# A change to a kernel

A Trainium2 kernel in raw Bass. Each change is traced through the code before it is run; then its result is given, and at the end why.

## The inputs

From the reference program:

~~~python
D_MODEL = 1024
BATCH = 1
SEQ = 256
DEPTH = 2
CTX_LEN = 256
GRID_W = 64
HEAD_DIM = 64
N_GROUPS = 4
GROUP_W = D_MODEL // N_GROUPS
MIX_W = N_GROUPS * GROUP_W
HEADS_PER_GROUP = GROUP_W // HEAD_DIM
CHUNK = 128
DIFF_D = HEAD_DIM // 2
NA_ROWS = 8
NA_COLS = 16
NA_QCOLS = 16
NA_KCOLS = 32
N_EXPERTS = 16
EXPERT_FF = D_MODEL
CAPACITY_FACTOR = 2
ROPE_BASE = 10000.0
EPS = 1e-6
DIFF_Q_BLOCK = 128
A_END = 2 * GROUP_W
B_END = A_END + GROUP_W
C_END = B_END + 3 * GROUP_W
IN_W = C_END + 3 * GROUP_W
N_MIXERS = 2
N_LRU_LAYERS = (DEPTH + 1) // 2
N_POOL_LAYERS = DEPTH // 2
D_FF = 11 * D_MODEL // 4
D_RNN = 5 * D_MODEL // 4
LRU_HEADS = 16
LRU_HEAD_DIM = D_RNN // LRU_HEADS
CONV_WIDTH = 4
LRU_C = 8.0
POOL_WINDOWS = (2, 4, 8, 16)
POOL_GROUPS = len(POOL_WINDOWS)
POOL_GROUP_DIM = D_MODEL // POOL_GROUPS
PLE_DIM = 256
RMS_EPS = 1e-6
_drawn_inputs = setup_inputs
def setup_inputs(seed=0):
    out = dict(first_inputs(seed))
    for name, value in second_inputs(seed + 1).items():
        if name != "x":
            out[name + "_2"] = value
    return out
def setup_inputs(seed=0):
    import zlib
    import numpy as np
    out = dict(_drawn_inputs(seed))
    spreads = {}
    factors = {'norm1_g': 5.895,
     'norm2_g': 5.801,
     'head_out_g': 4.436,
     'sgu_b': 199.858,
     'diff_qn_g': 8.0,
     'diff_kn_g': 8.0,
     'diff_lambda': 3.467,
     'na_qn_g': 8.0,
     'na_kn_g': 8.0,
     'na_rpb': 8.0,
     'lru_conv_b_2': 167.872,
     'lru_b_a_2': 200.0,
     'lru_b_x_2': 200.0,
     'pool_b_2': 56.217,
     'ple_norm_2': 194.432,
     'ffn1_norm_2': 8.0,
     'mix_norm_2': 5.462,
     'lru_w_a_2': 41.592,
     'lru_w_x_2': 23.392,
     'lru_a_param_2': 37.936,
     'pool_scale_2': 6.268,
     'ffn2_norm_2': 8.0,
     'lru_w_in_2': 8.0,
     'lru_conv_w_2': 8.0,
     'lru_w_out_2': 8.0,
     'ple_w_gate_2': 2.841}
    for name, (base, spread) in spreads.items():
        noise = np.random.default_rng([zlib.crc32(name.encode()), seed]).standard_normal(out[name].shape)
        drawn = base * np.exp(spread * noise) if base else spread * noise
        out[name] = jnp.asarray(drawn.astype(out[name].dtype))
    for name, factor in factors.items():
        out[name] = (out[name] * factor).astype(out[name].dtype)
    return out
~~~

## The kernel

This version passes the check below. Parts that the changes do not touch are left out, as marked.

~~~python
from contextlib import ExitStack
import math
import numpy as np
import concourse.bass as bass
from concourse import mybir
F32 = mybir.dt.float32
F32R = mybir.dt.float32r
BF16 = mybir.dt.bfloat16
ALU = mybir.AluOpType
ACT = mybir.ActivationFunctionType
AX = mybir.AxisListType.X
P = 128
D = 1024
KT = D // P
N = 256
# ... lines 16 to 18 left out
HEADS, HEAD = 4, 64
GROUP = HEADS * HEAD
# ... lines 21 to 47 left out
CONST = {"ident": P, "slot_row": CAP, "slot_col": 1, "band_c": P // DIFF, "band_d": P // HEAD, "cos": 4 * DIFF, "sin": 4 * DIFF}
# ... lines 49 to 53 left out
    for key, width in parts.items():
# ... lines 55 to 85 left out
def before(name, layer):
    return COUNTS[name] * layer
# ... lines 88 to 100 left out
def build(nc, dram, out_t):
    ctx = ExitStack()
    with ctx:
# ... lines 104 to 106 left out
        def sem(name):
            if name not in sems:
                sems[name] = ctx.enter_context(nc.semaphore(name))
            return sems[name]
# ... lines 111 to 130 left out
        mean_w = bass.AP(mean_col[:, :].tensor, mean_col[:, :].offset, [list(mean_col[:, :].ap[0]), [0, P]])
# ... lines 132 to 135 left out
        ps = ctx.enter_context(nc.psum_tensor("ps", [P, 8, 512], F32))
        def part(lo, hi):
# ... lines 138 to 146 stand in the diff
        fourier_in = part(12288, 13312).rearrange("p (c f) -> p c f", c=2)
        w_t = part(12288, 13312).rearrange("p (b k f) -> p b k f", b=2, k=4)
# ... lines 149 to 161 left out
        def biases(q, h):
            at = rel_bias[:, q, h, :]
            none = 2048 + columns(ATT, "no_bias").start
            return bass.AP(at.tensor, at.offset, [list(at.ap[0]), [none - N * (HEADS * q + h), 2], [1, N]])
        y_sq = att[:, columns(ATT, "cos_n").start:columns(ATT, "sin_n").stop]
# ... lines 167 to 208 left out
        ident = const[:, columns(CONST, "ident")]
# ... lines 210 to 246 left out
        chunk_at = {}
        loads, halved = [], []
        def stream(key, *chunks):
            chunk_at[key] = len(loads)
            for dmas, floats in chunks:
                loads.append(dmas)
                halved.append(floats)
        PLAIN, HALVED = (1, 0), (1, SLOT)
        for l in range(LAYERS):
            if l == 0:
                stream(("ada", 0), *[PLAIN] * 4)
            stream(("w_in", l), HALVED, HALVED, HALVED, (2, SLOT), (1, KT * GROUP))
            if l == 0:
                for step in range(1, 5):
                    stream(("ada", step), *[PLAIN] * 4)
            stream(("w_out", l), HALVED, HALVED)
# ... lines 263 to 284 left out
        parts_of = [2 if n >= chunk_at["ffn", 0] and f else 1 for n, f in enumerate(halved)]
        for l in range(LAYERS):
            for c in range(2):
                parts_of[chunk_at["w_in", l] + c] = 2
        parts_of[chunk_at["w_out", 1] + 1] = 2
# ... lines 290 to 302 stand in the diff
                slot_free.append(0)
                rest_free.append(0)
# ... lines 305 to 307 left out
            slot_of.append(slots[0])
            rest_of.append(slots[-1])
            slot_free.append(last_user.get(slots[0], -1) + 1)
            rest_free.append(last_user.get(slots[-1], -1) + 1)
# ... lines 312 to 318 left out
        def loaded(eng, n, j=0):
            if n in home_of:
                eng.wait_ge(sem("homes_loaded"), 16 * sum(len(a) for a in HOME_PIECES))
                return
# ... lines 323 to 337 stand in the diff
                dve.tensor_tensor(rest, slot(n)[:, at], lead, ALU.subtract).then_inc(sem("chunk_halved"), 1)
        def units(l):
# ... lines 340 to 344 left out
        def _(sp):
            loaded = sem("setup_loaded")
            sp.dma_start(cond_in[:, :, :], dram["cond_t"]).then_inc(loaded, 16)
            sp.dma_start(x_res[:, :, :], dram["tokens"]).then_inc(loaded, 16)
            sp.dma_start(vec1[:, :, :], dram["vec1"]).then_inc(loaded, 16)
            sp.dma_start(const[:, :], dram["const"]).then_inc(loaded, 16)
# ... lines 351 to 358 left out
            def tables(n):
# ... lines 360 to 362 left out
                loaded_tables.append(n)
# ... lines 364 to 368 left out
            def head_tables(l):
                if l > 0:
                    sp.wait_ge(sem("qk_ready"), 2 + before("qk_ready", l - 1))
                    sp.wait_ge(sem("sgu_done"), 1 + before("sgu_done", l - 1))
# ... lines 373 to 475 left out
        def _(pool):
            for l in range(LAYERS):
                if l == 0:
                    pool.wait_ge(sem("setup_loaded"), 16 * 4)
                pool.wait_ge(sem("qk_t_act"), 1 + before("qk_t_act", l))
                pool.wait_ge(sem("qk_t_dve"), 1 + before("qk_t_dve", l))
# ... lines 482 to 492 left out
                pool.wait_ge(sem("qk_t_act"), 3 + before("qk_t_act", l))
                pool.wait_ge(sem("qk_t_dve"), 3 + before("qk_t_dve", l))
# ... lines 495 to 541 left out
        def lead(act, d, gain):
            act.activation(h_lead[:, d, :], x_res[:, d, 0:N], ACT.Copy, scale=gain(d)).then_inc(sem("norm_led"), 1)
        def rest(dve, i, d, gain):
            dve.wait_ge(sem("norm_led"), KT * sum(in_halves(j) for j in range(i)) + d + 1)
# ... lines 546 to 637 left out
        def norm_tile(eng, i, k):
            eng.wait_ge(sem("norm_halved"), KT * sum(in_halves(j) for j in range(i)) + k + 1)
        SC = GROUP // P
# ... lines 641 to 650 left out
        def _(pe):
# ... lines 652 to 662 left out
            def stay_busy(bank, times):
                one = zeros[:, :]
                four = bass.AP(one.tensor, one.offset, [list(one.ap[0]), [0, 4], list(one.ap[1])])
                for _ in range(times):
                    pe.matmul(ps[:, bank, :], one, four, start=True, stop=True, skip_group_check=True)
# ... lines 668 to 674 stand in the diff
            def wide(bank, w, lo, both, start, stop):
                release(pe.matmul(ps[:, bank, :], w[0][:, lo:lo + P], both, start=start, stop=False, skip_group_check=True))
                return pe.matmul(ps[:, bank, 0:N], w[1][:, lo:lo + P], both[:, 0:N], start=False, stop=stop, skip_group_check=True)
            def chunk(n):
                loaded(pe, n)
            def ada_group(step):
                ada_products(step)
                ada_turn(step)
            def ada_products(step, pieces=range(KT // 2)):
                n = chunk_at["ada", step]
                if 0 in pieces:
                    pe.wait_ge(sem("cond_ready"), 2)
                    pe.wait_ge(sem("ada_mod"), step + 1)
                for k in (2 * i + half for i in pieces for half in range(2)):
                    if k % 2 == 0:
                        chunk(n + k // 2)
                    for j in range(4):
                        at = 2048 * (k % 2) + 512 * j
                        mm = pe.matmul(ps[32 * j:32 * j + 32, 7, :], cond[:, k, :], slot(n + k // 2)[:, at:at + 512],
                                       start=k == 0, stop=k == KT - 1)
                        if k == 0 and j == 0:
                            release(mm)
                    if k % 2:
                        mm.then_inc(weights_used, 1)
# ... lines 699 to 709 left out
            def first_ada_turn(half):
                pe.wait_ge(sem("ada_rows"), half + 1)
                for b in range(2):
                    own = slice(256 * half + P * b, 256 * half + P * b + P)
                    mm = pe.transpose(ps[:, 6, own], ada_rows[:, own], ident)
                mm.then_inc(sem("ada_turned"), 1)
            def ada_turn(step):
                pe.wait_ge(sem("ada_rows"), step + 2)
                for b in range(4):
                    mm = pe.transpose(ps[:, 7, P * b:P * b + P], ada_rows[:, P * b:P * b + P], ident)
                mm.then_inc(sem("ada_turned"), 1)
            def projection(l):
# ... lines 722 to 762 left out
                while j < len(jobs):
# ... lines 764 to 769 left out
                    for k in range(KT):
                        if t == 0 and k * parts_of[base + c] % KT == 0:
                            halved_chunk(base + c, k * parts_of[base + c] // KT)
# ... lines 773 to 779 left out
                    if c not in [a[0] for a in jobs[j:]]:
                        owed[0] += 1
# ... lines 782 to 813 stand in the diff
                pe.wait_ge(sem("rows_loaded"), 32 + before("rows_loaded", l))
                for h in range(HEADS):
                    v = gated[:, 0:tiles, GROUP + HEAD * h:GROUP + HEAD * h + HEAD]
# ... lines 817 to 819 left out
            def turn_qk(l, which):
                src = (qk_c, qk_d)[which]
                if which == 0:
                    for engine in ("act", "dve"):
                        pe.wait_ge(sem(f"proj_read_{engine}"), sum(j[4] == engine for j in proj_jobs(l)) + before(f"proj_read_{engine}", l))
                pe.wait_ge(sem("qk_ready"), which + 1 + before("qk_ready", l))
                for b in range(4):
                    for t in range(4 if l == 0 or b >= 2 else 2):
                        mm = pe.transpose(ps[:, b, P * t:P * t + P], src[:, t, P * b:P * b + P], ident)
# ... lines 829 to 831 left out
            def attention_c(l):
                todo = units(l)
                pe.wait_ge(sem("qk_t_act"), 2 + before("qk_t_act", l))
                pe.wait_ge(sem("qk_t_dve"), 2 + before("qk_t_dve", l))
                def scores(u):
                    q, h = todo[u]
# ... lines 838 to 845 stand in the diff
                                  qk_t[:, 2 + (2 * h + m) // 4, lo:lo + width], start=True, stop=True)\
# ... lines 847 to 868 stand in the diff
                    for j in range(tiles):
                        mm = pe.matmul(ps[:, 7, at:at + HEAD], w_t[:, u % 2, j, :],
                                       vals[:, lo // P + j, HEAD * h:HEAD * h + HEAD], start=j == 0, stop=j == tiles - 1)
                    mm.then_inc(sem("c_pv"), 1)
            def attention_d(l):
                todo = units(l)
                pe.wait_ge(sem("qk_t_act"), 4 + before("qk_t_act", l))
                pe.wait_ge(sem("qk_t_dve"), 4 + before("qk_t_dve", l))
# ... lines 877 to 887 left out
                def turn(u):
# ... lines 889 to 891 left out
                    for j in range(keys(todo[u][0])[1] // P):
                        mm = pe.transpose(ps[:, 4 + u % 2, P * j:P * j + P], expo[:, u % 4, P * j:P * j + P], ident)
                    mm.then_inc(sem("d_turned"), 1)
                turn(0)
                for u, (q, h) in enumerate(todo):
                    if u + 2 < len(todo):
                        scores(u + 2)
                    if l == 0 and u in ADA_UNITS:
                        i = ADA_UNITS.index(u)
                        ada_products(3 + i // 4, (i % 4,))
                    if l == 0 and u in (6, 13):
                        ada_turn(3 if u == 6 else 4)
# ... lines 904 to 915 left out
            def merge(l):
                tiles = 4 if l == 0 else 2
                width = P * tiles
                if l:
                    stay_busy(5, 5)
                for k in range(KT):
                    if k % 2 == 0:
                        if k and (l or k == 6):
                            stay_busy(5, (0, 2, 3, 4)[k // 2] if l else 6)
# ... lines 925 to 929 left out
                    for t in range(tiles):
                        mm = pe.transpose(ps[:, Y_BANKS[k], P * t:P * t + P], ycat[:, t, P * k:P * k + P], ident)
                    mm.then_inc(sem("y_turned"), 1)
                def mix_product(d, k):
                    at = 512 * k + P * (d % 4)
                    mm = exact(ps[:, MIX_BANKS[d], 0:width], half_cols(halves(chunk_at["w_out", l] + d // 4), at, at + P),
# ... lines 936 to 938 left out
                n = chunk_at["w_out", l]
# ... lines 940 to 944 left out
                for d in range(2, KT):
                    if d >= 6:
                        pe.wait_ge(sem("mix_added"), d - 5 + before("mix_added", l))
                    for k in range(KT):
                        if d == 4 and k * parts_of[n + 1] % KT == 0:
                            halved_chunk(n + 1, k * parts_of[n + 1] // KT)
# ... lines 951 to 954 left out
                        spread_shift(l)
                    if d == 5:
# ... lines 957 to 962 stand in the diff
                mm.then_inc(sem("logits"), 1)
            def spread_shift(l):
                pe.wait_ge(sem("logits"), 2 + before("logits", l))
                for s in range(2 if l == 0 else 1):
                    col = ident[0:2, s:s + 1]
                    row = bass.AP(col.tensor, col.offset, [list(col.ap[0]), [0, P]])
                    pe.matmul(ps[:, 7, EXPERTS * s:EXPERTS * s + EXPERTS], row, shift_rows, start=True, stop=True)
            def token_logits(l, batch):
# ... lines 971 to 976 left out
                if batch:
                    mm.then_inc(sem("logits"), 1)
            def sum_logits(l):
                pe.wait_ge(sem("logits"), 4 + before("logits", l))
# ... lines 981 to 983 left out
                mm.then_inc(sem("logits"), 1)
            def turn_tokens(l, j):
                half, t, bank = tokens_of(l, j)
                for k in range(4):
                    mm = pe.transpose(ps[:, bank, P * k:P * k + P], scaled_x(l, 4 * half + k)[:, P * t:P * t + P], ident)
                mm.then_inc(sem("h_turned"), 1)
            def token_means(l):
# ... lines 991 to 993 left out
                for t in range(4 if l == 0 else 2):
                    own, out = slice(P * t, P * t + P), ps[:, 7, 64 + t:65 + t]
# ... lines 996 to 1029 left out
            def gather_half(l, half):
# ... lines 1031 to 1037 left out
                for b in range(banks):
# ... lines 1039 to 1053 left out
                    if l == half == s == 0 and pair == 3:
                        pe.wait_ge(sem("ada_mod"), 7)
# ... lines 1056 to 1373 left out
            stay_busy(5, 38)
            pe.wait_ge(sem("setup_loaded"), 16 * 4)
            for l in range(LAYERS):
                norm_pe(pe, release, 2 * l)
                if l == 0:
                    first_ada_products(0, 0)
                    stay_busy(5, 6)
                    first_ada_products(0, 1)
                    stay_busy(5, 2)
                    first_ada_turn(0)
                    stay_busy(5, 9)
                else:
                    stay_busy(6, 4)
                projection(l)
                if l == 0:
                    pe.wait_ge(sem("tables_loaded"), 16 * 4)
# ... lines 1390 to 1398 stand in the diff
                pe.wait_ge(sem("c_out"), (4 if l == 0 else 2) + before("c_out", l))
                if l == 0:
                    ada_group(2)
# ... lines 1402 to 1415 left out
            stay_busy(7, 3)
            for j, d in enumerate(PLE_ORDER):
                pe.wait_ge(sem("norm_squares"), KT * LAST_NORM + j + 1)
                mm = pe.matmul(ps[:, mean_bank(LAST_NORM), 0:N], mean_w, squares(LAST_NORM)[:, d, :], start=j == 0, stop=j == KT - 1)
                if j == 4:
                    stay_busy(7, 4)
            mm.then_inc(sem("norm_mean"), 1)
        @block.scalar
        def _(act):
# ... lines 1425 to 1429 left out
            def ada_group(step):
                act.wait_ge(weights_used, chunk_at["ada", step] + 4)
                act.activation(ada_rows, ps[:, 7, :], ACT.Copy).then_inc(sem("ada_rows"), 1)
            def first_ada(half):
                act.wait_ge(weights_used, chunk_at["ada", 0] + 2 * half + 2)
                own = slice(256 * half, 256 * half + 256)
                act.activation(ada_rows[:, own], ps[:, 7, own], ACT.Copy).then_inc(sem("ada_rows"), 1)
            def projection(l, chunks, tiles=range(4)):
                for j, (c, t, lo, width, engine) in enumerate(proj_jobs(l)):
# ... lines 1439 to 1443 left out
                    elif c < 2:
                        ins = act.activation((qk_c, qk_d)[c][:, t, lo:lo + width], ps[:, j % 6, 0:width], ACT.Copy)
                    else:
                        tokens = 2 * N if l == 0 else N
                        ins = act.activation(fourier_in[:, t, 0:tokens], ps[:, j % 6, 0:tokens], ACT.Copy)
# ... lines 1449 to 1452 left out
            def qk_stats(l):
# ... lines 1454 to 1460 left out
                halve_lead(act, chunk_at["w_in", l] + 4)
# ... lines 1462 to 1464 left out
                for w in range(2):
                    act.activation(dst[:, :, w, :], src[:, :, 1 - w, :], ACT.Copy).then_inc(sem("c_swapped"), 1)
            def gate_stats(l):
# ... lines 1468 to 1470 left out
                act.activation(sq_v[:, 0:GROUP * tiles].rearrange("p (t f) -> p t f", t=tiles),
                               gated[:, 0:tiles, GROUP:2 * GROUP], ACT.Square).then_inc(sem("mix_squares"), 1)
                act.wait_ge(sem("mix_sums"), 3 + before("mix_sums", l))
                mix_std(96, 96 + 4 * tiles, HEAD)
# ... lines 1475 to 1484 stand in the diff
                    width = 512 if l == 0 or b >= 2 else N
                    act.activation(qk_t[:, b, 0:width], ps[:, b, 0:width], ACT.Copy).then_inc(sem("qk_t_act"), 1)
            def attention_c(l):
                todo = units(l)
                def softmax(u):
# ... lines 1490 to 1499 stand in the diff
                    softmax(u)
                for u, (q, h) in enumerate(todo):
# ... lines 1502 to 1504 left out
                        act.wait_ge(sem("c_pv"), u - 1 + before("c_pv", l))
                    act.activation(w_t[:, u % 2, 0:width // P, :].rearrange("p k f -> p (k f)"), ps[:, 6, 0:width],
# ... lines 1507 to 1512 stand in the diff
                    width = keys(todo[u][0])[1]
                    act.wait_ge(sem("d_max"), u + 1 + before("d_max", l))
                    if todo[u][0] < 2:
                        act.activation(expo[:, u % 4, :], expo[:, u % 4, :], ACT.Exp, bias=d_max[:, u:u + 1], scale=-1.0,
# ... lines 1517 to 1520 left out
                    act.activation(expo[:, u % 4, 0:width], ps[:, u % 3, 0:width], ACT.Exp, bias=d_max[:, u:u + 1],
                                   accum_out=d_den[:, u:u + 1]).then_inc(sem("d_exp"), 1)
                softmax(0)
                for u in range(len(todo)):
                    if l == 0 and u in (5, 12):
                        ada_group(3 if u == 5 else 4)
# ... lines 1527 to 1530 left out
                    if l == 0 and u == len(todo) // 2:
                        halve_lead(act, chunk_at["w_out", l])
# ... lines 1533 to 1538 left out
                    act.activation(w_t[:, u % 2, 0:width // P, :].rearrange("p k f -> p (k f)"), ps[:, 4 + u % 2, 0:width],
                                   ACT.Copy).then_inc(sem("d_wt"), 1)
            def y_squares(l, piece):
# ... lines 1542 to 1545 left out
                if piece == 0:
                    act.wait_ge(sem("sgu_done"), 1 + before("sgu_done", l))
                    act.wait_ge(sem("fourier_read"), tiles // 2 + before("fourier_read", l))
# ... lines 1549 to 1552 left out
                act.activation(y_sq[:, 0:tiles * heads * HEAD].rearrange("p (t f) -> p t f", t=tiles),
                               ycat[:, 0:tiles, lo:lo + heads * HEAD], ACT.Square).then_inc(sem("y_squares"), 1)
# ... lines 1555 to 1566 left out
            def route(l):
# ... lines 1568 to 1573 left out
                act.activation(logit[:, 0:EXPERTS * tiles], logit[:, 0:EXPERTS * tiles], ACT.Exp).then_inc(sem("logits_exp"), 1)
# ... lines 1575 to 1592 left out
            def experts(l):
# ... lines 1594 to 1596 left out
                for e in range(EXPERTS):
# ... lines 1598 to 1603 left out
                    if e == 0:
                        for s in range(streams):
                            act.wait_ge(sem("spread"), s + 1 + before("spread", l))
                            act.activation(aff_bc, ps[:, 4:8, 0:N], ACT.Copy).then_inc(sem("aff_copied"), 1)
# ... lines 1608 to 1618 left out
            def ffn_evict(i, c):
# ... lines 1620 to 1623 left out
                act.activation(gates, ps[:, bank:bank + 2, N:2 * N], ACT.Copy).then_inc(sem("ffn_products_rest"), 1)
# ... lines 1625 to 1627 left out
                act.activation(hidden, ps[:, up:up + 2, N:2 * N], ACT.Copy).then_inc(sem("ffn_products_rest"), 1)
# ... lines 1629 to 1631 left out
                act.activation(hid[:, 2 * c:2 * c + 2, 0:N], hidden, ACT.Copy).then_inc(sem("ffn_led"), 1)
# ... lines 1633 to 1636 left out
            def down_rest(i, d):
                if not narrow(i, d):
                    act.wait_ge(sem("ffn_summed"), KT * i + d + 1)
                    act.activation(down_f[:, d % 2, :], ps[:, d, N:2 * N], ACT.Copy).then_inc(sem("ffn_down_rest"), 1)
# ... lines 1641 to 1664 left out
            def lru():
# ... lines 1666 to 1681 left out
                for o in range(RT):
                    act.activation(l_a[:, o, :], l_r[:, o, :], ACT.Exp, scale=lru_s[5][:, o:o + 1]).then_inc(sem("lru_a"), 1)
# ... lines 1684 to 1695 left out
                for o in range(RT):
                    act.wait_ge(sem("lru_out"), o + 1)
                    act.activation(y_lead[:, o, :], l_gate[:, o, :], ACT.Copy).then_inc(sem("lru_led"), 1)
# ... lines 1699 to 1706 left out
            def pool_gains():
                n, gain = chunk_at["pool", 0], norm_gain("mix_norm", 1)
                loaded(act, n)
                for k in range(KT):
                    w = slot(n)[:, GROUP * k:GROUP * k + GROUP]
                    act.activation(w, w, ACT.Copy, scale=gain(k)).then_inc(sem("pool_gained"), 1)
# ... lines 1713 to 1784 left out
            for l in range(LAYERS):
# ... lines 1786 to 1789 left out
                if l == 0:
                    act.activation(exp_table, eps_col[:, 0:1], ACT.Sqrt)
                    halve_lead(act, n, 0)
# ... lines 1793 to 1795 left out
                    halve_lead(act, n, 1)
# ... lines 1797 to 1799 left out
                    halve_lead(act, n + 1)
                    first_lead(act, 1, 1)
                    projection(l, (0,))
                    halve_lead(act, n + 2)
                    projection(l, (1,))
                else:
                    norm_act_by_stream(act, 2, rstd, 0)
                    halve_lead(act, n, 1)
# ... lines 1808 to 1810 left out
                    halve_lead(act, n + 1)
                    norm_in_lead(act, 2, shift, (1,))
                    projection(l, (0, 1), range(2))
                    halve_lead(act, n + 2)
                    projection(l, (0, 1), range(2, 4))
                halve_lead(act, n + 3)
                if l == 0:
                    act.wait_ge(sem("setup_made"), SETUP["lru_abs"])
                    act.activation(lru_s[1][:, :], lru_s[0][:, :], ACT.Exp, scale=-1.0).then_inc(sem("lam_exp"), 1)
                act.wait_ge(sem("lam_sum"), l + 1)
                act.activation(lam_sum, lam_sum, ACT.Exp).then_inc(sem("lam_exp"), 1)
                qk_stats(l)
                projection(l, (2,))
                gate_stats(l)
                projection(l, (4,))
# ... lines 1826 to 1833 stand in the diff
                if l == 0:
                    ada_group(2)
                attention_d(l)
# ... lines 1837 to 1848 left out
                halve_lead(act, chunk_at["w_out", l] + 1)
# ... lines 1850 to 1852 left out
                if l == 0:
                    halve_lead(act, chunk_at["w_in", 1], 0)
            n, gain, start = chunk_at["ffn", 0], norm_gain("ffn1_norm", 0), LAST_GROUP + before("moe_added", 1)
            halve_lead(act, n, 0)
            for d in range(KT):
                act.wait_ge(sem("moe_added"), start + d + 1)
                lead(act, d, gain)
                if d == 1:
                    halve_lead(act, n, 1)
            for d in range(KT):
                square(act, 2 * LAYERS, d)
            halve_lead(act, n + 1)
# ... lines 1865 to 1875 left out
        def _(dve):
# ... lines 1877 to 1886 left out
            def ada_group(step):
                l, i = divmod(step, 3)
                dve.wait_ge(sem("ada_turned"), step + 2)
                turned = ps[:, 7, :].rearrange("p (b j s) -> p j b s", b=4, j=4)[:, :, :, 0:2]
                bias = vec1[:, l, 16 * i:16 * i + 16].rearrange("p (j b) -> p j b", b=4)
                dst = mod[:, l, 16 * i:16 * i + 16, :].rearrange("p (j b) s -> p j b s", b=4)
                for s in range(2):
                    ins = dve.tensor_tensor(dst[:, :, :, s], turned[:, :, :, s], bias, ALU.add)
                    if s == 0:
                        link(ins)
                ins.then_inc(sem("ada_mod"), 1)
                dve.wait_ge(sem("ada_mod"), step + 2)
            def first_ada(half):
# ... lines 1900 to 1910 left out
                ins.then_inc(sem("ada_mod"), 1)
                dve.wait_ge(sem("ada_mod"), half + 1)
# ... lines 1913 to 1950 left out
            def qk_norms(l):
# ... lines 1952 to 1961 left out
                halve_rest(dve, chunk_at["w_in", l] + 4)
                dve.wait_ge(sem("c_swapped"), 2 + before("c_swapped", l))
                sw = swapped.rearrange("p (t f) -> p t f", t=4)
                for t in range(4):
                    for src, table in ((qk_c[:, t, :], rope_cos), (sw[:, t, :], rope_sin)):
                        v = src.rearrange("p (w g d) -> p w g d", w=2, d=DIFF)
                        ins = dve.tensor_tensor(v, v, bc_mid(table[:, t, :, :], 8), ALU.mult)
# ... lines 1969 to 1978 left out
            def gate_norm(l):
                tiles = 4 if l == 0 else 2
                group_sums(l, 2, sq_v[:, 0:GROUP * tiles], 96, 4 * tiles, HEAD)
                dve.wait_ge(sem("mix_std"), 3 + before("mix_std", l))
                link(dve.reciprocal(mix_ss[:, 96:96 + 4 * tiles], mix_ss[:, 96:96 + 4 * tiles]))
                for t in range(tiles):
                    v = gated[:, t, GROUP:2 * GROUP].rearrange("p (g d) -> p g d", d=HEAD)
                    ins = dve.tensor_tensor(v, v, bc(mix_ss[:, 96 + 4 * t:100 + 4 * t], HEAD), ALU.mult)
                ins.then_inc(sem("v_normed"), 1)
            def spatial_gating(l):
# ... lines 1989 to 1992 left out
                for h in range(HEADS):
                    cols = slice(HEAD * h, HEAD * h + HEAD)
                    mixed = ps[:, 4 + h // 2, N * (h % 2):N * (h % 2) + HEAD * tiles].rearrange("p (t c) -> p t c", t=tiles)
# ... lines 1996 to 2006 stand in the diff
                    width = 512 if l == 0 or b >= 2 else N
                    dve.tensor_copy(qk_t[:, b, 0:width], ps[:, b, 0:width]).then_inc(sem("qk_t_dve"), 1)
            def attention_c(l):
# ... lines 2010 to 2017 left out
                def read_out(q):
# ... lines 2019 to 2021 left out
                    y, out = (a.rearrange("p (h d) -> p h d", d=HEAD) for a in (ycat[:, q, 2 * GROUP:3 * GROUP], ps[:, 7, 0:GROUP]))
                    dve.tensor_tensor(y, out, bc(den, HEAD), ALU.mult).then_inc(sem("c_out"), 1)
                def weights(u):
                    width = keys(todo[u][0])[1]
                    den = c_den[:, 2 * u:2 * u + 2]
# ... lines 2027 to 2039 stand in the diff
                    if u + 3 < len(todo):
# ... lines 2041 to 2046 stand in the diff
                def maximum(u):
                    width = keys(todo[u][0])[1]
                    dve.wait_ge(sem("d_scores"), u + 1 + before("d_scores", l))
                    if todo[u][0] < 2:
# ... lines 2051 to 2055 left out
                        dve.tensor_tensor_reduce(expo[:, u % 4, :].rearrange("p (a n) -> p a n", a=2),
# ... lines 2057 to 2061 left out
                def scale_out(u):
                    q, h = todo[u]
                    dve.wait_ge(sem("d_pv"), u + 1 + before("d_pv", l))
                    dve.tensor_scalar(ycat[:, q, 3 * GROUP + HEAD * h:3 * GROUP + HEAD * h + HEAD],
# ... lines 2066 to 2068 left out
                for u in range(len(todo)):
                    if l == 0 and u in (7, 14):
                        ada_group(3 if u == 7 else 4)
# ... lines 2072 to 2075 left out
                    if l == 0 and u == len(todo) // 2:
                        halve_rest(dve, chunk_at["w_out", l])
# ... lines 2078 to 2134 left out
            def route(l):
# ... lines 2136 to 2148 left out
                dve.wait_ge(sem("logits"), 3 + before("logits", l))
                dve.tensor_copy(logit_parts[:, 0:P * tiles], ps[:, 0, 0:P * tiles]).then_inc(sem("logits"), 1)
# ... lines 2151 to 2153 left out
                dve.wait_ge(sem("logits"), 5 + before("logits", l))
# ... lines 2155 to 2492 left out
            for l in range(LAYERS):
                n = chunk_at["w_in", l]
                if l == 0:
                    shift = mod[:, 0, 0:KT, :]
                    halve_rest(dve, n, 0)
# ... lines 2498 to 2505 left out
                    halve_rest(dve, n, 1)
# ... lines 2507 to 2512 left out
                    halve_rest(dve, n + 1)
# ... lines 2514 to 2520 left out
                halve_rest(dve, n + 2)
                halve_rest(dve, n + 3)
# ... lines 2523 to 2525 left out
                lam_value(l)
                read_qk_t(l, 0)
# ... lines 2528 to 2540 stand in the diff
                    y_norm(l, 0)
                    y_sums(l, 3)
# ... lines 2543 to 2556 left out
                if l == 0:
                    halve_rest(dve, chunk_at["w_in", 1], 0)
            n, gain = chunk_at["ffn", 0], norm_gain("ffn1_norm", 0)
            moe_add(1, 3, range(4))
            halve_rest(dve, n, 0)
# ... lines 2562 to 2566 left out
            halve_rest(dve, n, 1)
# ... lines 2568 to 2571 left out
            halve_rest(dve, n + 1)
# ... lines 2573 to 2636 left out
    both = [np.concatenate([feat(a[n + "_2"][l]) for l in range(LAYERS)], 1)
            for n in ("ffn1_norm", "mix_norm", "ffn2_norm", "ple_norm")]
# ... lines 2639 to 2681 left out
        both = [krows(w, 0, 2).reshape(P, -1) for w in (a["ple_w_proj_2"][l], a["p_2"][l, 0].T)]
# ... lines 2683 to 2736 left out
~~~

## The check

Each version is built for the chip and then run in the instruction-level simulator with its race detector on. The run must end, and the outputs must be finite and agree with the reference within bounds. A version can fail by a data race, a semaphore race, a deadlock, NaN or inf, wrong values, a read of memory that it has not written, or a refusal by the build. The simulator fills memory that was never written with NaN and refuses most reads of bytes that still belong to an earlier tile.

## Change 1, to the kernel above

~~~diff
--- before.py
+++ after.py
@@ -138,9 +138,19 @@
             return arena[:, lo:hi]
         ycat = part(0, 4096).rearrange("p (t f) -> p t f", t=4)
         gated = part(4096, 6144).rearrange("p (t f) -> p t f", t=4)
-        uv = part(4096, 6144).rearrange("p (t c w f) -> p t c w f", t=4, c=2, w=2)
         qk_c = part(6144, 8192).rearrange("p (t f) -> p t f", t=4)
         expo = part(4096, 7168).rearrange("p (b f) -> p b f", b=6)
+        def uv_flat(l):
+            return part(4096, 6144).rearrange("p (t f) -> p t f", t=4) if l == 0 else \
+                part(2048, 3072).rearrange("p (t f) -> p t f", t=2)
+        def uv(l):
+            return uv_flat(l).rearrange("p t (c w f) -> p t c w f", c=2, w=2)
+        def uv_bank(l, t):
+            return t if l == 0 else 6 + t
+        def fourier_bank(l, s):
+            return 7 if l else 6 + s
+        def weights_at(u):
+            return 2 * ((u + 2) % 3)
         q_band = part(7168, 8192).rearrange("p (b f) -> p b f", b=8)
         qk_d = part(8192, 10240).rearrange("p (t f) -> p t f", t=4)
         vals = part(10240, 12288).rearrange("p (t f) -> p t f", t=4)
@@ -290,13 +300,15 @@
         for l in range(LAYERS):
             for c in range(3, 6):
                 parts_of[expert_chunk(l, EXPERTS - 1) + c] = 2
+        steps_of = list(parts_of)
+        steps_of[chunk_at["w_out", 1]] = 4
         home_of = {chunk_at["experts", 1] + 7 + i: i for i in range(len(HOME_PIECES))}
         slot_of, rest_of = [], []
         slot_free, rest_free = [], []
         halved_before = []
         last_user, at = {}, 0
         for n, floats in enumerate(halved):
-            halved_before.append(sum(p for f, p in zip(halved[:n], parts_of) if f > 0))
+            halved_before.append(sum(p for f, p in zip(halved[:n], steps_of) if f > 0))
             if n in home_of:
                 slot_of.append(None)
                 rest_of.append(None)
@@ -323,15 +335,15 @@
             same = [m for m in range(n + 1) if slot_of[m] == slot_of[n] and j < parts_of[m]]
             eng.wait_ge(slot_loaded[slot_of[n]][j], 16 * sum(loads[m] for m in same))
         def piece(n, j):
-            return slice(halved[n] * j // parts_of[n], halved[n] * (j + 1) // parts_of[n])
+            return slice(halved[n] * j // steps_of[n], halved[n] * (j + 1) // steps_of[n])
         def halve_lead(act, n, j=None):
-            for i in range(parts_of[n]) if j is None else (j,):
-                loaded(act, n, i)
+            for i in range(steps_of[n]) if j is None else (j,):
+                loaded(act, n, i * parts_of[n] // steps_of[n])
                 act.wait_ge(weights_used, rest_free[n])
                 at = piece(n, i)
                 act.activation(halves(n)[0][:, at], slot(n)[:, at], ACT.Copy).then_inc(sem("chunk_lead"), 1)
         def halve_rest(dve, n, j=None):
-            for i in range(parts_of[n]) if j is None else (j,):
+            for i in range(steps_of[n]) if j is None else (j,):
                 dve.wait_ge(sem("chunk_lead"), halved_before[n] + i + 1)
                 at = piece(n, i)
                 lead, rest = (a[:, at] for a in halves(n))
@@ -668,7 +680,7 @@
             def h_tile(k):
                 return h_lead[:, k, :], h_rest[:, k, :]
             def halved_chunk(n, j=None):
-                pe.wait_ge(sem("chunk_halved"), halved_before[n] + (parts_of[n] if j is None else j + 1))
+                pe.wait_ge(sem("chunk_halved"), halved_before[n] + (steps_of[n] if j is None else j + 1))
             def halved_for(n, k, tiles):
                 if k in (0, tiles // 2):
                     halved_chunk(n, k and 1)
@@ -782,32 +794,30 @@
             def fourier_channels(l):
                 pe.wait_ge(sem("cs_loaded"), 16 + before("cs_loaded", l))
                 tiles = 4 if l == 0 else 2
-                pe.wait_ge(sem("qk_t_act"), 2 + before("qk_t_act", l))
-                pe.wait_ge(sem("qk_t_dve"), 2 + before("qk_t_dve", l))
+                if l == 0:
+                    pe.wait_ge(sem("qk_t_act"), 2 + before("qk_t_act", l))
+                    pe.wait_ge(sem("qk_t_dve"), 2 + before("qk_t_dve", l))
                 cs = att[:, columns(ATT, "cs_d")]
                 for t in range(tiles):
                     for c in range(SC):
-                        mm = pe.matmul(ps[:, t, 2 * P * c:2 * P * c + 2 * P], fourier_in[:, c, P * t:P * t + P], cs,
+                        mm = pe.matmul(ps[:, uv_bank(l, t), 2 * P * c:2 * P * c + 2 * P], fourier_in[:, c, P * t:P * t + P], cs,
                                        start=True, stop=True)
                     mm.then_inc(sem("fourier_uv"), 1)
-            def fourier_tokens(l):
-                if l:
-                    stay_busy(7, 26)
+            def fourier_tokens(l, s):
                 pe.wait_ge(sem("att_loaded"), 16 + before("att_loaded", l))
                 cos_n = att[:, columns(ATT, "cos_n")].rearrange("p (a n) -> p a n", a=2)
                 sin_n = att[:, columns(ATT, "sin_n")].rearrange("p (a n) -> p a n", a=2)
-                for s in range(2 if l == 0 else 1):
-                    if s == 0:
-                        pe.wait_ge(sem("sgu_done"), 1 + before("sgu_done", l))
-                    for nt in range(2):
-                        pe.wait_ge(sem("uv_ready"), 2 * s + 2 + before("uv_ready", l))
-                        step = 0
-                        for a in range(2):
-                            for w, table in enumerate((cos_n, sin_n)):
-                                mm = pe.matmul(ps[:, 4 + s, N * nt:N * nt + N], table[:, a, P * nt:P * nt + P],
-                                               uv[:, 2 * s + a, :, w, :], start=step == 0, stop=step == 3)
-                                step += 1
-                        mm.then_inc(sem("fourier_done"), 1)
+                pe.wait_ge(sem("uv_ready"), 2 * s + 2 + before("uv_ready", l))
+                if l == 0 and s:
+                    pe.wait_ge(sem("ada_mod"), 3)
+                for nt in range(2):
+                    step = 0
+                    for a in range(2):
+                        for w, table in enumerate((cos_n, sin_n)):
+                            mm = pe.matmul(ps[:, fourier_bank(l, s), N * nt:N * nt + N], table[:, a, P * nt:P * nt + P],
+                                           uv(l)[:, 2 * s + a, :, w, :], start=step == 0, stop=step == 3)
+                            step += 1
+                    mm.then_inc(sem("fourier_done"), 1)
             def spatial_gating(l):
                 tiles = 4 if l == 0 else 2
                 pe.wait_ge(sem("v_normed"), 1 + before("v_normed", l))
@@ -838,8 +848,10 @@
                     lo, width = keys(q)
                     if u >= 3:
                         pe.wait_ge(sem("c_exp"), 2 * (u - 2) + before("c_exp", l))
+                    if u == 1 and l == 0:
+                        pe.wait_ge(sem("uv_ready"), 4)
                     if u == 2:
-                        pe.wait_ge(sem("fourier_read"), (2 if l == 0 else 1) + before("fourier_read", l))
+                        pe.wait_ge(sem("sgu_done"), 1 + before("sgu_done", l))
                     pe.wait_ge(sem("c_bands"), u + 1 + before("c_bands", l))
                     for m in range(2):
                         pe.matmul(ps[:, 2 * (u % 3) + m, 0:width], q_band[:, 2 * (u % 4) + m, :],
@@ -847,22 +859,26 @@
                             .then_inc(sem("c_scores"), 1)
                 for u in range(3):
                     scores(u)
-                stay_busy(6, 5)
                 shift_logits(l)
+                fourier_tokens(l, 1 - l)
                 for u, (q, h) in enumerate(todo):
                     lo, width = keys(q)
                     tiles = width // P
                     pe.wait_ge(sem("c_weights"), u + 1 + before("c_weights", l))
+                    if u == 0:
+                        pe.wait_ge(sem("logits"), 2 + before("logits", l))
                     if u >= 1:
                         pe.wait_ge(sem("c_wt"), u + before("c_wt", l))
                     for j in range(tiles):
-                        mm = pe.transpose(ps[:, 6, P * j:P * j + P], expo[:, 2 * (u % 3), P * j:P * j + P], ident)
+                        mm = pe.transpose(ps[:, 6, P * j:P * j + P], expo[:, weights_at(u), P * j:P * j + P], ident)
                     mm.then_inc(sem("c_turned"), 1)
                     if u + 3 < len(todo):
                         scores(u + 3)
                     else:
                         stay_busy(2 * (u % 3), 3)
                     pe.wait_ge(sem("c_wt"), u + 1 + before("c_wt", l))
+                    if u == 0:
+                        pe.wait_ge(sem("fourier_read"), (2 if l == 0 else 1) + before("fourier_read", l))
                     if h == 0 and q >= 1:
                         pe.wait_ge(sem("c_out"), q + before("c_out", l))
                     at = HEAD * h
@@ -957,6 +973,10 @@
                         token_logits(l, 0)
             def shift_logits(l):
                 pe.wait_ge(sem("ada_mod"), 3 if l == 0 else 6)
+                if l == 0:
+                    pe.wait_ge(sem("fourier_read"), 1)
+                else:
+                    pe.wait_ge(sem("uv_ready"), 1 + before("uv_ready", l))
                 for k in range(KT):
                     mm = pe.matmul(ps[0:2, 6, 0:EXPERTS], mod[:, l, 3 * KT + k, 0:2], router_sb[:, l, k, 0:EXPERTS],
                                    start=k == 0, stop=k == KT - 1)
@@ -1390,9 +1410,11 @@
                 turn_qk(l, 0)
                 spatial_gating(l)
                 if l == 0:
-                    ada_group(1)
+                    ada_products(1)
                 fourier_channels(l)
-                fourier_tokens(l)
+                if l == 0:
+                    ada_turn(1)
+                    fourier_tokens(l, 0)
                 attention_c(l)
                 pe.wait_ge(sem("c_exp"), 2 * len(units(l)) + before("c_exp", l))
                 turn_qk(l, 1)
@@ -1475,10 +1497,9 @@
             def read_fourier_uv(l):
                 for t in range(4 if l == 0 else 2):
                     act.wait_ge(sem("fourier_uv"), t + 1 + before("fourier_uv", l))
-                    if t == 0:
-                        act.wait_ge(sem("sgu_done"), 1 + before("sgu_done", l))
-                    act.activation(uv_flat[:, t, :], ps[:, t, :], ACT.Copy).then_inc(sem("uv_ready"), 1)
-            uv_flat = part(4096, 6144).rearrange("p (t f) -> p t f", t=4)
+                    if t == 0 and l == 0:
+                        act.wait_ge(sem("sgu_done"), 1)
+                    act.activation(uv_flat(l)[:, t, :], ps[:, uv_bank(l, t), :], ACT.Copy).then_inc(sem("uv_ready"), 1)
             def read_qk_t(l, which):
                 for b in (0, 2):
                     act.wait_ge(sem("qk_turned"), 4 * which + b + 1 + before("qk_turned", l))
@@ -1490,10 +1511,14 @@
                     width = keys(todo[u][0])[1]
                     if u >= 3:
                         act.wait_ge(sem("c_turned"), u - 2 + before("c_turned", l))
+                    if u == 1:
+                        act.wait_ge(sem("sgu_done"), 1 + before("sgu_done", l))
+                    if u == 2 and l == 0:
+                        act.wait_ge(sem("fourier_done"), 4)
                     for m in range(2):
                         i = 2 * u + m
                         act.wait_ge(sem("c_max"), i + 1 + before("c_max", l))
-                        act.activation(expo[:, 2 * (u % 3) + m, 0:width], ps[:, 2 * (u % 3) + m, 0:width], ACT.Exp,
+                        act.activation(expo[:, weights_at(u) + m, 0:width], ps[:, 2 * (u % 3) + m, 0:width], ACT.Exp,
                                        bias=c_max[:, i:i + 1], accum_out=c_den[:, i:i + 1]).then_inc(sem("c_exp"), 1)
                 act.wait_ge(sem("qk_turned"), 4 + before("qk_turned", l))
                 for u in range(3):
@@ -1507,6 +1532,8 @@
                                    ACT.Copy).then_inc(sem("c_wt"), 1)
                     if u + 3 < len(todo):
                         softmax(u + 3)
+                    if l and u + 4 >= len(todo):
+                        halve_lead(act, chunk_at["w_out", l], u + 4 - len(todo))
             def attention_d(l):
                 todo = units(l)
                 def softmax(u):
@@ -1826,8 +1853,6 @@
                 read_qk_t(l, 0)
                 if l == 0:
                     ada_group(1)
-                else:
-                    halve_lead(act, chunk_at["w_out", l])
                 read_fourier_uv(l)
                 attention_c(l)
                 read_qk_t(l, 1)
@@ -1996,11 +2021,10 @@
                     ins = dve.scalar_tensor_tensor(ycat[:, 0:tiles, cols], mixed, b[:, h:h + 1], gated[:, 0:tiles, cols],
                                                    ALU.add, ALU.mult)
                 ins.then_inc(sem("sgu_done"), 1)
-            def read_fourier(l):
-                for s in range(2 if l == 0 else 1):
-                    dve.wait_ge(sem("fourier_done"), 2 * s + 2 + before("fourier_done", l))
-                    dve.tensor_copy(ycat[:, 2 * s:2 * s + 2, GROUP:2 * GROUP],
-                                    ps[:, 4 + s, :].rearrange("p (t f) -> p t f", t=2)).then_inc(sem("fourier_read"), 1)
+            def read_fourier(l, s):
+                dve.wait_ge(sem("fourier_done"), 2 * s + 2 + before("fourier_done", l))
+                dve.tensor_copy(ycat[:, 2 * s:2 * s + 2, GROUP:2 * GROUP],
+                                ps[:, fourier_bank(l, s), :].rearrange("p (t f) -> p t f", t=2)).then_inc(sem("fourier_read"), 1)
             def read_qk_t(l, which):
                 for b in (1, 3):
                     dve.wait_ge(sem("qk_turned"), 4 * which + b + 1 + before("qk_turned", l))
@@ -2027,13 +2051,14 @@
                     dve.wait_ge(sem("c_exp"), 2 * u + 2 + before("c_exp", l))
                     link(dve.reciprocal(den[:, 1:2], den[:, 1:2]))
                     link(dve.scalar_tensor_tensor(den[:, 1:2], den[:, 1:2], neg_lam, den[:, 0:1], ALU.mult, ALU.mult))
-                    e0, e1 = (expo[:, 2 * (u % 3) + m, 0:width] for m in range(2))
+                    e0, e1 = (expo[:, weights_at(u) + m, 0:width] for m in range(2))
                     dve.scalar_tensor_tensor(e0, e1, den[:, 1:2], e0, ALU.mult, ALU.add).then_inc(sem("c_weights"), 1)
                 for u in range(3):
                     maxima(u)
                 dve.wait_ge(sem("logits"), 1 + before("logits", l))
                 dve.tensor_copy(shift_rows, ps[0:2, 6, 0:EXPERTS]).then_inc(sem("logits"), 1)
                 weights(0)
+                read_fourier(l, 1 - l)
                 for u, (q, h) in enumerate(todo):
                     if u + 1 < len(todo):
                         weights(u + 1)
@@ -2041,6 +2066,9 @@
                         maxima(u + 3)
                     if h == 0 and q > 0:
                         read_out(q - 1)
+                if l:
+                    for j in range(3):
+                        halve_rest(dve, chunk_at["w_out", l], j)
                 read_out(todo[-1][0])
             def attention_d(l):
                 todo = units(l)
@@ -2528,13 +2556,13 @@
                 spatial_gating(l)
                 if l == 0:
                     ada_group(1)
-                else:
-                    halve_rest(dve, chunk_at["w_out", l])
-                read_fourier(l)
+                    read_fourier(l, 0)
                 attention_c(l)
                 read_qk_t(l, 1)
                 if l == 0:
                     ada_group(2)
+                else:
+                    halve_rest(dve, chunk_at["w_out", l], 3)
                 attention_d(l)
                 gains(l, 1)
                 if l:
~~~

### Trace

1. Hunks in order.
- Views: `uv(l)` and `uv_flat(l)` (arena 4096-6144 for l=0, 2048-3072 for l=1), `uv_bank` (t, or 6+t), `fourier_bank` (6+s, or 7), `weights_at(u)` (expo pair 4,0,2).
- `steps_of`: chunk `w_out,1` is halved in 4 steps. `halved_before`, `piece`, `halve_lead`, `halve_rest` and `halved_chunk` follow it.
- PE `fourier_channels`: new banks, and the qk_t waits only in layer 0.
- PE `fourier_tokens(l, s)`: one stream per call, no `sgu_done` wait, and `ada_mod` 3 for l=0, s=1.
- PE `attention_c`: `uv_ready` 4 at u=1, `sgu_done` at u=2, tokens after `shift_logits`, `logits` 2 before bank 6, `fourier_read` before bank 7.
- `shift_logits`: waits on `fourier_read` or `uv_ready`.
- PE main: ada products and turn are split around the channels.
- ACT: new uv destination and banks, softmax waits, `w_out` lead pieces inside attention C.
- DVE: `read_fourier(l, s)` split, rest pieces 0-2 inside C, and 3 after `read_qk_t(l,1)`.

2. Halving counts. `w_out,1` has `parts_of` 1 and `steps_of` 4. `loaded(act, n, i * parts_of[n] // steps_of[n])` gives part 0 for i=0..3, and the slices are quarters of the chunk. `halved_before` of later chunks rises by 3, and so do the increments of `chunk_lead` and `chunk_halved`. ACT order in layer 1 is w_in+4 in `qk_stats`, then w_out pieces at u=4,5,6,7 (todo has 8 units, so u+4-8 = 0,1,2,3), then w_out+1. DVE order is w_in+4, pieces 0,1,2, then 3. Both match the numbering.

3. Can PE read chunk `w_out,1` after only one piece? The first mix products are in left-out lines, so their wait is not visible. Closing it needs another order: the merge consumes y values that DVE normalises after `attention_d`, and `halve_rest(dve, chunk_at["w_out", l], 3)` stands before `attention_d` on that queue. Even a wait for one piece would be covered, provided the y transposes wait for the norm, as the data requires.

4. Can the moved halving deadlock? DVE in layer 1 waits for lead piece 2 before `read_out(1)`. ACT reaches it at u=6, which needs c_turned 7 and c_pv 5. PE needs c_weights up to 7, issued by DVE inside its loop, and `c_out` 1, given by `read_out(0)` at u=4. Nothing there needs `read_out(1)`. Piece 3 needs ACT u=7, which needs c_weights 8, also in the loop. No cycle.

5. Layer 0, banks 0-3. Channels write bank t after qk_t_act 2 and qk_t_dve 2. ACT empties them with uv_ready 1..4. `fourier_tokens(0, 0)` waits for uv_ready 2, so scores(0) on banks 0,1 is covered. scores(1) on banks 2,3 waits for uv_ready 4. scores(2) on banks 4,5 waits for sgu_done, set after DVE read `mixed`. All three close.

6. Layer 0, bank 6. The earlier reader is DVE in `first_ada`. `ada_products(1)` waits for `ada_mod` 2, after both halves. Tokens s=0 then write bank 6, DVE reads it (fourier_read 1), `shift_logits` waits for that 1, DVE copies the rows (logits 2), and the first transpose waits for logits 2. Every handover of the bank has a wait.

7. Layer 0, bank 7. Products go to bank 7; ACT copies them, `ada_rows` 3; `ada_turn(1)` waits step+2 = 3; DVE reads and raises `ada_mod` to 3; tokens s=1 wait for `ada_mod` 3. DVE `read_fourier(0, 1)` waits fourier_done 4 and gives fourier_read 2, and the u=0 PV product waits for 2. The two-bank overlap is closed.

8. Layer 1, banks 6 and 7. Channels write 6 and 7 without the qk_t waits. Those guarded banks 0-3, no longer written here; attention C repeats them before scores(0). The preceding visible use is `stay_busy(6, 4)` on PE itself and the norm mean, whose result the projection depends on. `shift_logits` waits uv_ready 1+4 = 5, so ACT has left bank 6. Tokens(1,0) write bank 7 after uv_ready 6. The PV waits fourier_read 1+2 = 3. Closed for printed users.

9. Expo against uv and gated. softmax(0) writes buffers 4,5 at 6144-7168, formerly qk_c tiles 0,1; ACT waited for qk_turned 4. softmax(1) writes 4096-5120, gated tiles 0,1 and in layer 0 uv tiles 0,1. It waits for sgu_done. Are the token reads of uv 0,1 finished? softmax(1) waits for c_max 4; DVE computes that after `read_fourier(l, 0)`, which waited for fourier_done 2. Yes. softmax(2) writes 5120-6144, uv tiles 2,3, and waits `fourier_done` 4, all four groups of layer 0.

10. Later trips. softmax(3) writes buffer `weights_at(3)` = 4, last turned by unit 0; wait c_turned 1. softmax(7) writes `weights_at(7)` = 0, last turned by unit 4; wait c_turned 5. The DVE weights and the PE transposes use the same function, while scores stay in bank 2*(u%3). Attention D writes expo only after d_scores, which PE issues after all C transposes, and TensorE matmuls complete in program order per the Trainium skill's PSUM page.

11. uv in layer 1 lies at 2048-3072, ycat tile 2. Layer 1 uses `tiles` = 2, so ycat 0-2048. ACT no longer waits for sgu_done there. Could another scratch view live there? Views in lines 149-161 are left out, but scratch of qk and gate norms is finished by then: the uv write waits for fourier_uv, whose PE instructions follow `spatial_gating`, which waited for `v_normed`. ACT is the only writer, PE reads after uv_ready 6. Size: 2 x 512 = 1024 columns, exact.

12. w_t shares 12288-13312 with `fourier_in`. The first w_t write waits for c_turned 1, later on PE than the channels. Closed.

13. Cycle check of the C prologue in layer 0. PE: scores 0-2, shift_logits (fourier_read 1, given by DVE before C), tokens(0,1) (uv_ready 4, ACT before C; ada_mod 3, DVE before C), then c_weights 1. ACT softmax(2) waits fourier_done 4, from PE with no need of softmax. DVE: maxima 0-2, logits 1, weights(0) needing c_exp 2, read_fourier(0,1). In layer 1 `1 - l` = 0 gives s=0 on both sides: fourier_done 2+4 = 6. No cycle, and the totals per layer (4 done, 2 read, 4 uv in layer 0) are unchanged.

14. Weighing: no fault is found in the printed lines. The riskiest new access is softmax(2) over uv tiles 2,3, closed by `act.wait_ge(sem("fourier_done"), 4)`. The remaining doubt is in left-out views and any hand-written halving count. The version is expected to pass.

Verdict before the run: it passes the check (chance of passing: 86 in 100).

### Result

The version passed the check. It also gave the right result on a Trainium2 chip.

## Why change 1 passed

A near version failed with a data race:

~~~text
PsumBankConflict: PSUM bank conflict (core 0): PE WRITE(ps) and the earlier Activation READ(ps) both use PSUM bank 6, partitions 0-31, and nothing orders them: the earlier instruction is Activation instruction #331 and engine PE is only synchronized with Activation instructions through #330.
Prior Instruction I-12852 : ACT Activation wait:S[fourier_uv]>=5 out=[dt.float32@arena_set+2048:[[16384, 128], [1, 512]]] in=[dt.float32@ps_set+3072:[[4096, 128], [1, 512]], 0, 1, 0] func=ActivationFunctionType.Copy  update:S[uv_ready]++1
[cut]
~~~

From that version to this one:

~~~diff
--- before.py
+++ after.py
@@ -976,4 +976,6 @@
                 if l == 0:
                     pe.wait_ge(sem("fourier_read"), 1)
+                else:
+                    pe.wait_ge(sem("uv_ready"), 1 + before("uv_ready", l))
                 for k in range(KT):
                     mm = pe.matmul(ps[0:2, 6, 0:EXPERTS], mod[:, l, 3 * KT + k, 0:2], router_sb[:, l, k, 0:EXPERTS],
~~~

The easiest place to break is bank 6 in layer 1. `uv_bank` returns `6 + t`, so `fourier_channels(1)` puts its t=0 product there. ACT then copies it out with `act.activation(uv_flat(l)[:, t, :], ps[:, uv_bank(l, t), :], ACT.Copy)`. Next, `shift_logits` has PE write `ps[0:2, 6, 0:EXPERTS]`, and it now stands before `fourier_tokens`, whose `uv_ready` wait comes too late to help.

The line that keeps it right is `pe.wait_ge(sem("uv_ready"), 1 + before("uv_ready", l))`. Layer 0 gives four increments, so it waits for 5, the increment attached to that ACT copy.

The near version lacks exactly this `else` branch. Its message names the pair: the prior instruction I-12852 waits `fourier_uv` >= 5, reads `ps_set+3072` (3072 / 512 = bank 6), writes `arena_set+2048` (the layer 1 home of uv) and raises `uv_ready`. PE was ordered with ACT only through #330, and the copy is #331. That the PE write is the `shift_logits` matmul is likely; the message prints no PE instruction id.

The deciding rule is in the message and agrees with the Trainium skill's PSUM page: two engines on one bank and 32-partition quadrant must be ordered, even where their addresses differ. The two output partitions lie in quadrant 0-31.

In layer 0 the bank passes through `fourier_read` 1 instead.

The trace in hindsight. Step 8 decided it: "shift_logits waits uv_ready 1+4 = 5, so ACT has left bank 6". The near run shows that this wait is needed. Step 14 named softmax(2) over uv tiles 2,3 as the riskiest access; no run shows what removing that wait would do (not run).

Step 9 has one false number: "softmax(1) waits for c_max 4". For m=0, i is 2, so its first write waits for 3; only m=1 waits for 4. The conclusion stands, since `read_fourier(l, 0)` precedes every layer 0 maximum on DVE.

Steps 3, 8, 11 and 12 rested partly on left-out lines: the first mix products, the earlier users of banks 6 and 7, the other arena views and the w_t wait. The pass settles these for the simulated run, and the chip gave the right result.

To carry over. When a change moves a product into a PSUM bank that a later TensorE write reuses, find the wait that orders that write after the other engine's read of the bank, separately for each layer, and compare its value with the increment of that very read.
